# A change to a kernel

A Trainium2 kernel in Tile. Each change is traced through the code before it is run; then its result is given, and at the end why.

## The inputs

From the reference program:

~~~python
D_MODEL = 1024
BATCH = 1
SEQ = 512
DEPTH = 1
HEAD_DIM = 64
RMS_EPS = 1e-6
NEG_INF = -1e30
ATTN_SCALE = HEAD_DIM ** -0.5
POOL_WIDTH = 512
POOL_GROUPS = 4
POOL_GROUP_DIM = POOL_WIDTH // POOL_GROUPS
POOL_WINDOWS = (2, 4, 8, 16)
SWA_Q_HEADS = 8
SWA_KV_HEADS = 2
SWA_GROUP = SWA_Q_HEADS // SWA_KV_HEADS
SWA_WINDOW = 128
SWA_BLOCK = 128
SWA_WIDTH = SWA_Q_HEADS * HEAD_DIM
SWA_KV_WIDTH = SWA_KV_HEADS * HEAD_DIM
MOBA_HEADS = 8
MOBA_BLOCK = 256
MOBA_TOPK = 3
MOBA_Q_CHUNK = 64
MOBA_WIDTH = MOBA_HEADS * HEAD_DIM
N_BRANCH = 3
IN_SIZES = (POOL_WIDTH, POOL_WIDTH,
            SWA_WIDTH, SWA_KV_WIDTH, SWA_KV_WIDTH, SWA_WIDTH,
            MOBA_WIDTH, MOBA_WIDTH, MOBA_WIDTH, MOBA_WIDTH,
            N_BRANCH * D_MODEL)
IN_WIDTH = sum(IN_SIZES)
kernel_name = "hybrid_pool_swa_moba_gated_merge"
_drawn_inputs = setup_inputs
def setup_inputs(seed: int = 0) -> dict:
    key = jax.random.key(seed)
    ks = jax.random.split(key, 11)
    nrm = jax.random.normal
    x = nrm(ks[0], (BATCH, SEQ, D_MODEL), jnp.float32)
    norm_g = 1.0 + 0.05 * nrm(ks[1], (DEPTH, D_MODEL), jnp.float32)
    w_in = nrm(ks[2], (DEPTH, D_MODEL, IN_WIDTH), jnp.float32) * D_MODEL ** -0.5
    pool_w = nrm(ks[3], (DEPTH, POOL_GROUPS, POOL_GROUP_DIM, POOL_GROUP_DIM), jnp.float32) * POOL_GROUP_DIM ** -0.5
    pool_scale = 1.0 + 0.1 * nrm(ks[4], (DEPTH, POOL_WIDTH), jnp.float32)
    sink_logits = 0.5 * nrm(ks[5], (DEPTH, SWA_Q_HEADS), jnp.float32)
    w_proj_a = nrm(ks[6], (DEPTH, POOL_WIDTH, D_MODEL), jnp.float32) * POOL_WIDTH ** -0.5
    w_proj_b = nrm(ks[7], (DEPTH, SWA_WIDTH, D_MODEL), jnp.float32) * SWA_WIDTH ** -0.5
    w_proj_c = nrm(ks[8], (DEPTH, MOBA_WIDTH, D_MODEL), jnp.float32) * MOBA_WIDTH ** -0.5
    w_out = nrm(ks[9], (DEPTH, D_MODEL, D_MODEL), jnp.float32) * D_MODEL ** -0.5
    final_norm_g = 1.0 + 0.05 * nrm(ks[10], (D_MODEL,), jnp.float32)
    return {"x": x, "norm_g": norm_g, "w_in": w_in, "pool_w": pool_w, "pool_scale": pool_scale,
            "sink_logits": sink_logits, "w_proj_a": w_proj_a, "w_proj_b": w_proj_b,
            "w_proj_c": w_proj_c, "w_out": w_out, "final_norm_g": final_norm_g}
def setup_inputs(seed=0):
    import zlib
    import numpy as np
    out = dict(_drawn_inputs(seed))
    spreads = {}
    factors = {'sink_logits': 26.121}
    for name, (base, spread) in spreads.items():
        noise = np.random.default_rng([zlib.crc32(name.encode()), seed]).standard_normal(out[name].shape)
        drawn = base * np.exp(spread * noise) if base else spread * noise
        out[name] = __import__('jax').numpy.asarray(drawn.astype(out[name].dtype))
    for name, factor in factors.items():
        out[name] = (out[name] * factor).astype(out[name].dtype)
    return out
~~~

## The kernel

This version passes the check below.

~~~python
from contextlib import ExitStack
import concourse.bass as bass
import concourse.tile as tile
from concourse import mybir
from concourse._compat import with_exitstack
from concourse.masks import make_identity
F32 = mybir.dt.float32
F32R = mybir.dt.float32r
I32 = mybir.dt.int32
AF = mybir.ActivationFunctionType
OP = mybir.AluOpType
P = 128
D = 1024
S = 512
KT = D // P
NT = S // P
HD = 64
NEG = -1e30
BIG = 3e38
EPS = 1e-6
SCALE = HD ** -0.5
WINDOWS = (2, 4, 8, 16)
WIDTHS = (("ax", 512), ("az", 512), ("bq", 512), ("bk", 128), ("bv", 128), ("bz", 512),
          ("cq", 512), ("ck", 512), ("cv", 512), ("cz", 512), ("ga", D), ("gb", D), ("gc", D))
UNITS = ([("cq", i) for i in range(4)] + [(n, i) for i in range(4) for n in ("ck", "cv")]
         + [("bk", 0), ("bv", 0)] + [(n, i) for n in ("bq", "ax", "az", "bz", "cz") for i in range(4)])
TAIL = 3
def weight_blocks():
    blocks = [(u, 1024) for u in UNITS]
    late = []
    for j in range(KT):
        blocks.append((("ga", j), 1024))
        if late:
            blocks.append((("wo", late.pop()), 1024))
        blocks += [(("gb", j), 1024), (("gc", j), 1024), (("pab", j), 1024), (("pc", j), 512)]
        if j < KT - TAIL:
            late.append(j)
    blocks += [(("wo", j), 1024) for j in range(KT - TAIL, KT)]
    return blocks
@with_exitstack
def trunk(ctx: ExitStack, tc: tile.TileContext, a, out: bass.AP):
    nc = tc.nc
    pool = ctx.enter_context(tc.tile_pool(name="sb", bufs=1))
    psum = ctx.enter_context(tc.tile_pool(name="ps", bufs=2, space=bass.MemoryType.PSUM))
    ctx.enter_context(tc.manual_schedule())
    def const(name, shape, dt=F32):
        return pool.tile(shape, dt, name=name, tag=name, bufs=1)
    def t2(dt, name):
        return pool.tile([P, S], dt, name=name, tag="t2", bufs=40)
    def bank(tag, name):
        return psum.tile([P, 512], F32, name=name, tag=tag, bufs=2)
    blocks = weight_blocks()
    index = {name: n for n, (name, _) in enumerate(blocks)}
    raw_w, w_hi, w_lo = {}, {}, {}
    done = {"load": 0, "split": 0}
    def raw_tile(n):
        raw_w[n] = pool.tile([P, 1024], F32, name=f"wr{n}", tag="wr", bufs=4)
        return raw_w[n]
    def load_upto(n):
        while done["load"] <= min(n, len(blocks) - 1):
            m = done["load"]
            cols = blocks[m][1]
            nc.sync.dma_start(raw_tile(m)[:, :cols], a["w"][m][:, :cols])
            done["load"] += 1
    def parts_of(n):
        w_hi[n] = pool.tile([P, 1024], F32R, name=f"wh{n}", tag="wh", bufs=3)
        w_lo[n] = pool.tile([P, 1024], F32R, name=f"wl{n}", tag="wl", bufs=3)
    def split_cols(n, c):
        nc.scalar.copy(w_hi[n][:, c], raw_w[n][:, c])
        nc.vector.tensor_sub(w_lo[n][:, c], raw_w[n][:, c], w_hi[n][:, c].bitcast(F32))
    def split_upto(n):
        while done["split"] <= min(n, len(blocks) - 1):
            m = done["split"]
            parts_of(m)
            split_cols(m, slice(0, blocks[m][1]))
            done["split"] += 1
            load_upto(m + 4)
    def weights(name):
        n = index[name]
        split_upto(n + 2)
        return w_hi[n], w_lo[n]
    def split(src, name):
        hi, lo = t2(F32R, name + "h"), t2(F32R, name + "l")
        nc.scalar.copy(hi, src)
        nc.vector.tensor_sub(lo, src, hi.bitcast(F32))
        return hi, lo
    def mm3(ps, lh, ll, rh, rl, start, stop):
        nc.tensor.matmul(ps, lh, rh, start=start, stop=False)
        nc.tensor.matmul(ps, lh, rl, start=False, stop=False)
        nc.tensor.matmul(ps, ll, rh, start=False, stop=stop)
    g_sb = const("g_sb", [P, KT])
    nc.scalar.dma_start(g_sb, a["norm_g"])
    xT = [t2(F32, f"xT{k}") for k in range(KT)]
    for n in range(2):
        raw_tile(n)
    for k in range(KT):
        nc.sync.dma_start(xT[k], a["xT"][:, k, :])
        if k % 2 == 0:
            c = slice(k * P, (k + 2) * P)
            for n in range(2):
                nc.sync.dma_start(raw_w[n][:, c], a["w"][n][:, c])
    done["load"] = 2
    load_upto(3)
    xn = pool.tile([P, NT, D], F32, name="xn", tag="v", bufs=1, padded_shape=[P, 5, 1024])
    for t in range(NT):
        nc.sync.dma_start(xn[:, t, :], a["x"][t * P:(t + 1) * P, :])
    sink_sb = const("sink_sb", [P, 8])
    nc.gpsimd.dma_start(sink_sb, bass.AP(tensor=a["sink"].tensor, offset=a["sink"].offset, ap=[[0, P], [1, 8]]))
    psc_sb = const("psc_sb", [P, 4])
    nc.gpsimd.dma_start(psc_sb, a["pool_scale"])
    pw_raw = const("pw_raw", [P, 512])
    nc.gpsimd.dma_start(pw_raw, a["pool_w"])
    fg_sb = const("fg_sb", [P, D])
    nc.gpsimd.dma_start(fg_sb, bass.AP(tensor=a["fg"].tensor, offset=a["fg"].offset, ap=[[0, P], [1, D]]))
    ident = const("ident", [P, P])
    make_identity(nc, ident)
    mask_c = const("mask_c", [P, 512])
    nc.gpsimd.memset(mask_c, 0.0)
    nc.gpsimd.affine_select(out=mask_c[:, 384:], in_=mask_c[:, 384:], compare_op=OP.is_ge, fill=NEG,
                            base=0, pattern=[[-1, P]], channel_multiplier=1)
    mask_s = const("mask_s", [P, 256])
    nc.gpsimd.memset(mask_s, 0.0)
    nc.gpsimd.affine_select(out=mask_s[:, :P], in_=mask_s[:, :P], compare_op=OP.is_gt, fill=NEG,
                            base=0, pattern=[[1, P]], channel_multiplier=-1)
    nc.gpsimd.affine_select(out=mask_s[:, P:], in_=mask_s[:, P:], compare_op=OP.is_ge, fill=NEG,
                            base=0, pattern=[[-1, P]], channel_multiplier=1)
    count = const("count", [P, 16], I32)
    nc.gpsimd.iota(count, pattern=[[1, 16]], base=1, channel_multiplier=0)
    inv_count = const("inv_count", [P, 16])
    xg = []
    for n in range(2):
        parts_of(n)
    first = [bank("big", f"acc{n}") for n in range(2)]
    for k in range(KT):
        hi, lo = t2(F32R, f"xgh{k}"), t2(F32R, f"xgl{k}")
        if k % 2 == 0:
            for n in range(2):
                split_cols(n, slice(k * P, (k + 2) * P))
        nc.scalar.activation(hi, xT[k], AF.Copy, scale=g_sb[:, k:k + 1])
        nc.vector.scalar_tensor_tensor(lo, xT[k], g_sb[:, k:k + 1], hi.bitcast(F32),
                                       op0=OP.mult, op1=OP.subtract)
        xg.append((hi, lo))
        for n in range(2):
            c = slice(k * P, (k + 1) * P)
            mm3(first[n], w_hi[n][:, c], w_lo[n][:, c], hi, lo, k == 0, k == KT - 1)
    done["split"] = 2
    small = const("small", [P, 32])
    rstd = const("rstd", [P, NT])
    nscale = const("nscale", [P, NT])
    nsink = const("nsink", [P, 8])
    rstd_bc = const("rstd_bc", [P, S])
    hT = []
    def rsqrt_mean(dst, ss, v, s, t):
        nc.vector.tensor_scalar(v, ss, 1.0 / D, EPS, op0=OP.mult, op1=OP.add)
        nc.scalar.sqrt(s, v)
        nc.vector.reciprocal(s, s)
        nc.vector.tensor_mul(t, s, s)
        nc.vector.tensor_mul(t, t, v)
        nc.vector.tensor_scalar(t, t, -0.5, 1.5, op0=OP.mult, op1=OP.add)
        nc.vector.tensor_mul(dst, s, t)
    def norm_rows():
        for t in range(NT):
            junk = pool.tile([P, 1536], F32, name=f"junk{t}", tag="p", bufs=2)
            nc.scalar.activation(junk[:, :D], xn[:, t, :], AF.Square, accum_out=small[:, t:t + 1])
        rsqrt_mean(rstd, small[:, 0:4], small[:, 4:8], small[:, 8:12], small[:, 12:16])
        nc.vector.tensor_scalar_mul(nscale, rstd, -SCALE)
        nc.vector.tensor_scalar_mul(nsink, sink_sb, -1.0)
        nc.vector.tensor_copy(inv_count, count)
        nc.vector.reciprocal(inv_count, inv_count)
    def norm_bcast():
        ps = bank("T", "ps_bc")
        for t in range(NT):
            nc.tensor.transpose(ps[:, t * P:(t + 1) * P], rstd[:, t:t + 1].to_broadcast([P, P]), ident)
        nc.scalar.copy(rstd_bc, ps)
    def normed(k):
        tmp = t2(F32, f"ht{k}")
        nc.vector.scalar_tensor_tensor(tmp, xT[k], g_sb[:, k:k + 1], rstd_bc, op0=OP.mult, op1=OP.mult)
        hi, lo = const(f"hh{k}", [P, S], F32R), const(f"hl{k}", [P, S], F32R)
        nc.scalar.copy(hi, tmp)
        nc.vector.tensor_sub(lo, tmp, hi.bitcast(F32))
        hT.append((hi, lo))
    parts, full = {}, {}
    pw = []
    vt = []
    def evacuate(u, ps):
        kind, i = u
        if kind in ("cq", "ck", "bq", "bk"):
            parts[u] = split(ps, f"{kind}{i}")
        elif kind == "cz":
            if i == 0:
                for z in [(n, m) for n in ("az", "bz") for m in range(4)]:
                    nc.scalar.activation(full[z], full[z], AF.Silu)
            full[u] = t2(F32, f"{kind}{i}")
            nc.scalar.activation(full[u], ps, AF.Silu)
        else:
            full[u] = t2(F32, f"{kind}{i}")
            nc.scalar.copy(full[u], ps)
            if kind == "ax":
                pool_windows(i)
    def turn_v(u):
        src = full.pop(u)
        h = 2 * u[1] if u[0] == "cv" else 8
        ps = bank("T", f"ps_v{h}")
        for t in range(NT):
            nc.tensor.transpose(ps[:, t * P:(t + 1) * P], src[:, t * P:(t + 1) * P], ident)
        if not vt:
            vt.append(pool.tile([P, NT, 10, 2, HD], F32R, name="vt", tag="v", bufs=1))
        p4 = ps.rearrange("p (t h d) -> p t h d", t=NT, h=2)
        for n in range(2):
            hi, lo = vt[0][:, :, h + n, 0, :], vt[0][:, :, h + n, 1, :]
            nc.scalar.copy(hi, p4[:, :, n, :])
            nc.vector.tensor_sub(lo, p4[:, :, n, :], hi.bitcast(F32))
    def pool_windows(i):
        w = WINDOWS[i]
        x = full.pop(("ax", i))
        cur, n = x, 1
        while n < w:
            nxt = t2(F32, f"xs{i}_{n}")
            nc.gpsimd.tensor_copy(nxt[:, :n], cur[:, :n])
            nc.vector.tensor_add(nxt[:, n:], cur[:, n:], cur[:, :S - n])
            cur, n = nxt, 2 * n
        pooled = t2(F32, f"pooled{i}")
        nc.vector.scalar_tensor_tensor(pooled, cur, 1.0 / w, x, op0=OP.mult, op1=OP.subtract)
        e = w - 1
        nc.vector.tensor_mul(pooled[:, :e], cur[:, :e], inv_count[:, :e])
        nc.vector.tensor_sub(pooled[:, :e], pooled[:, :e], x[:, :e])
        parts["pooled", i] = split(pooled, f"po{i}")
    def pool_mix(i):
        if not pw:
            pw.extend(split(pw_raw, "pw"))
        ps = bank("PV", f"ps_mix{i}")
        c = slice(i * P, (i + 1) * P)
        mm3(ps, pw[0][:, c], pw[1][:, c], *parts["pooled", i], True, True)
        full["oa", i] = t2(F32, f"oa{i}")
        nc.scalar.activation(full["oa", i], ps, AF.Copy, scale=psc_sb[:, i:i + 1])
    heads = {}
    class Head:
        pass
    def head(s):
        if s not in heads:
            h = heads[s] = Head()
            h.moba = s < 8
            n = s if h.moba else s - 8
            h.block, par = divmod(n, 2)
            h.rows = slice(par * HD, (par + 1) * HD)
            h.low = par == 0
            h.sink = h.block + 4 * par
            h.v = n if h.moba else 8 + par
            h.q = parts["cq" if h.moba else "bq", h.block]
            h.k = parts[("ck", h.block) if h.moba else ("bk", 0)]
            h.p = pool.tile([P, 1536], F32, name=f"p{s}", tag="p", bufs=2)
            h.st = pool.tile([P, 16], F32, name=f"st{s}", tag="st", bufs=4)
            h.pt, h.o = {}, None
        return heads[s]
    def place(h, i):
        if h.moba:
            return 64 * i * (i + 1), (i + 1) * P, 0
        return 256 * i, P if i == 0 else 256, max(0, i - 1) * P
    def score(s, i):
        h = head(s)
        at, n, k0 = place(h, i)
        wide = max(n, 192)
        ps = bank("S", f"ps_s{s}_{i}")
        qc, kc = slice(i * P, (i + 1) * P), slice(k0, k0 + wide)
        mm3(ps[:, :wide], h.q[0][h.rows, qc], h.q[1][h.rows, qc], h.k[0][h.rows, kc], h.k[1][h.rows, kc],
            True, True)
        dst = h.p[:, at:at + n]
        if h.moba:
            mask, scale, least = mask_c[:, 512 - n:], nscale[:, i:i + 1], BIG
        else:
            mask, scale, least = mask_s[:, 256 - n:], -SCALE, nsink[:, h.sink:h.sink + 1]
        nc.vector.tensor_tensor_reduce(out=dst, in0=ps[:, :n], in1=mask, scale=scale, scalar=least,
                                       op0=OP.add, op1=OP.min, accum_out=h.st[:, i:i + 1])
        nc.scalar.activation(dst, dst, AF.Exp, bias=h.st[:, i:i + 1], scale=-1.0,
                             accum_out=h.st[:, 4 + i:5 + i])
        if i == NT - 1 and not h.moba:
            nc.scalar.activation(h.st[:, 8:12], h.st[:, 0:4], AF.Exp, bias=sink_sb[:, h.sink:h.sink + 1])
    def normalise(s):
        h = head(s)
        if not h.moba:
            nc.vector.tensor_add(h.st[:, 4:8], h.st[:, 4:8], h.st[:, 8:12])
        nc.vector.reciprocal(h.st[:, 12:16], h.st[:, 4:8])
        for i in range(NT):
            at, n, _ = place(h, i)
            dst = h.p[:, at:at + n]
            nc.vector.tensor_scalar_mul(dst, dst, h.st[:, 12 + i:13 + i])
    def turn(s, b):
        h = head(s)
        if h.moba:
            cells = ([(0, i) for i in range(4)], [(1, i) for i in range(1, 4)],
                     [(2, 2), (2, 3), None, (3, 3)])[b]
        else:
            cells = ([(0, 0), (0, 1), (2, 2), (2, 3)], [(1, 1), (1, 2), None, (3, 3)])[b]
        ps = bank("T", f"ps_t{s}_{b}")
        x, gap = 0, None
        for cell in cells:
            if cell is None:
                gap = x
                x += 64
                continue
            j, i = cell
            at, n, k0 = place(h, i)
            off = at + j * P - k0
            nc.tensor.transpose(ps[:, x:x + P], h.p[:, off:off + P], ident)
            x += P
        hi, lo = t2(F32R, f"pth{s}_{b}"), t2(F32R, f"ptl{s}_{b}")
        if gap is None:
            spans = [slice(0, x)]
        else:
            spans = [slice(0, gap), slice(gap + 64, x)]
            for t in (hi, lo):
                nc.gpsimd.memset(t[:, gap:gap + 64].bitcast(F32), 0.0)
        for c in spans:
            nc.scalar.copy(hi[:, c], ps[:, c])
            nc.vector.tensor_sub(lo[:, c], ps[:, c], hi[:, c].bitcast(F32))
        h.pt[b] = hi, lo
    def weigh(s, half):
        h = head(s)
        if h.moba:
            steps = [(0, 0, 0, 512, 0), (1, 1, 0, 384, 128), (2, 2, 0, 256, 256), (2, 3, 256, 192, 320)]
        else:
            steps = [(0, 0, 0, 256, 0), (0, 2, 256, 256, 256), (1, 1, 0, 256, 128), (1, 3, 256, 192, 320)]
        if h.o is None:
            h.o = bank("PV", f"ps_o{s}")
        for n in (0, 1) if half == 0 else (2, 3):
            b, j, x, w, q0 = steps[n]
            v = vt[0][:, j, h.v, :, :]
            for e in range(2):
                nc.tensor.matmul(h.o[:, q0:q0 + w], v, h.pt[b][e][:, x:x + w],
                                 start=n == 0 and e == 0, stop=n == 3 and e == 1)
        if half == 1:
            kind = "oc" if h.moba else "ob"
            if h.low:
                full[kind, h.block] = t2(F32, f"{kind}{h.block}")
            rest = t2(F32, f"rest{s}")
            nc.scalar.copy(rest[:HD, :], h.o[HD:, :])
            nc.vector.tensor_add(full[kind, h.block][h.rows, :], h.o[:HD, :], rest[:HD, :])
    todo = {}
    def at(chunk, f, *args):
        todo.setdefault(chunk, []).append((f, args))
    START, STEP = 43, 12
    chunk_of = {u: KT * n for n, u in enumerate(UNITS)}
    at(16, norm_rows)
    at(22, norm_bcast)
    for k in range(KT):
        at(23 + k, normed, k)
    for u in UNITS:
        if u[0] in ("cv", "bv"):
            at(chunk_of[u] + KT + 2, turn_v, u)
        if u[0] == "ax":
            at(chunk_of[u] + KT + 10, pool_mix, u[1])
    for s in range(16):
        c = START + STEP * s
        for i, d in enumerate((0, 2, 4, 5)):
            at(c + d, score, s, i)
        at(c + 10, normalise, s)
        for b, d in enumerate((7, 8, 9) if s < 8 else (7, 9)):
            at(c + STEP + d, turn, s, b)
        for half, d in enumerate((1, 3)):
            at(c + 2 * STEP + d, weigh, s, half)
    chunk = 16
    def tick():
        nonlocal chunk
        for f, args in todo.pop(chunk, ()):
            f(*args)
        chunk += 1
    for n in range(2):
        evacuate(UNITS[n], first[n])
    split_upto(3)
    for u in UNITS[2:]:
        src = xg if u[0] == "cq" else hT
        wh, wl = weights(u)
        ps = bank("big", f"acc_{u[0]}{u[1]}")
        for k in range(KT):
            c = slice(k * P, (k + 1) * P)
            if k == KT - 1 and u[0] != "cq":
                pass
            mm3(ps, wh[:, c], wl[:, c], *src[k], k == 0, k == KT - 1)
            if k == KT - 1:
                evacuate(u, ps)
            tick()
    assert not todo, sorted(todo)
    acc = pool.tile([P, NT, D], F32, name="acc", tag="v", bufs=1, padded_shape=[P, 5, 1024])
    for t in range(NT):
        nc.gpsimd.dma_start(acc[:, t, :], a["x"][t * P:(t + 1) * P, :])
    y = {}
    def gated(n, i):
        o, z = full["o" + n, i], full[n + "z", i]
        nc.vector.tensor_mul(o, o, z)
        y[n, i] = split(o, f"y{n}{i}")
    def gate(n, j, sig, m):
        wh, wl = weights(("g" + n, j))
        ps = bank("big", f"ps_g{n}{j}")
        for k in range(KT):
            c = slice(k * P, (k + 1) * P)
            mm3(ps, wh[:, c], wl[:, c], *hT[k], k == 0, k == KT - 1)
        nc.scalar.activation(sig[:, m * S:(m + 1) * S], ps, AF.Sigmoid)
    merged = {}
    def project(j, sig):
        m = t2(F32, f"m{j}")
        for b, n in enumerate("abc"):
            if b < 2:
                wh, wl = weights(("pab", j))
                at0 = b * 512
            else:
                wh, wl = weights(("pc", j))
                at0 = 0
            ps = bank("T", f"ps_p{n}{j}")
            for i in range(4):
                c = slice(at0 + i * P, at0 + (i + 1) * P)
                mm3(ps, wh[:, c], wl[:, c], *y[n, i], i == 0, i == 3)
            sg = sig[:, b * S:(b + 1) * S]
            if b == 0:
                nc.vector.tensor_mul(m, ps, sg)
            else:
                t = t2(F32, f"t{n}{j}")
                nc.vector.tensor_mul(t, ps, sg)
                nc.vector.tensor_add(m, m, t)
        merged[j] = split(m, f"mg{j}")
    turns = [0]
    def out_bank(name):
        turns[0] += 1
        return bank(("S", "PV")[turns[0] % 2], name)
    def project_out(j):
        wh, wl = weights(("wo", j))
        for t in range(NT):
            for hf in range(2):
                ps = out_bank(f"ps_y{j}_{t}{hf}")
                tc_, c = slice(t * P, (t + 1) * P), slice(hf * 512, (hf + 1) * 512)
                mm3(ps, merged[j][0][:, tc_], merged[j][1][:, tc_], wh[:, c], wl[:, c], True, True)
                nc.vector.tensor_add(acc[:, t, c], acc[:, t, c], ps)
    for j in range(KT):
        sig = pool.tile([P, 1536], F32, name=f"sig{j}", tag="p", bufs=2)
        gate("a", j, sig, 0)
        if j == 0:
            for i in range(4):
                gated("a", i)
        if 0 < j <= KT - TAIL:
            project_out(j - 1)
        gate("b", j, sig, 1)
        if j == 0:
            for i in range(4):
                gated("b", i)
        gate("c", j, sig, 2)
        if j == 0:
            for i in range(4):
                gated("c", i)
        project(j, sig)
    last = range(KT - TAIL, KT)
    wo = [weights(("wo", j)) for j in last]
    accs = {}
    def tail_mm(t, hf, js):
        tc_, c = slice(t * P, (t + 1) * P), slice(hf * 512, (hf + 1) * 512)
        if (t, hf) not in accs:
            accs[t, hf] = bank({0: "S", 1: "PV", 2: "T", 3: "big"}[t], f"ps_z{t}{hf}")
        for j in js:
            mm3(accs[t, hf], merged[j][0][:, tc_], merged[j][1][:, tc_], wo[j - last[0]][0][:, c],
                wo[j - last[0]][1][:, c], j == last[0], j == last[-1])
    ss = const("ss", [P, 32])
    def tail_half(t, hf):
        c = slice(hf * 512, (hf + 1) * 512)
        nc.vector.tensor_add(acc[:, t, c], acc[:, t, c], accs[t, hf])
        junk = pool.tile([P, 1536], F32, name=f"sq{t}{hf}", tag="p", bufs=2)
        nc.scalar.activation(junk[:, :512], acc[:, t, c], AF.Square, accum_out=ss[:, 8 * t + hf:8 * t + hf + 1])
    def tail_norm(t):
        col = [ss[:, 8 * t + n:8 * t + n + 1] for n in range(8)]
        nc.vector.tensor_add(col[2], col[0], col[1])
        rsqrt_mean(col[6], col[2], col[3], col[4], col[5])
        for hf in range(2):
            c = slice(hf * 512, (hf + 1) * 512)
            nc.vector.scalar_tensor_tensor(acc[:, t, c], acc[:, t, c], col[6], fg_sb[:, c],
                                           op0=OP.mult, op1=OP.mult)
            nc.sync.dma_start(out[t * P:(t + 1) * P, c], acc[:, t, c])
    for t, hf in ((0, 0), (0, 1), (1, 0), (1, 1)):
        tail_mm(t, hf, last[:-1])
    for t in range(NT):
        for hf in range(2):
            tail_mm(t, hf, last[-1:] if t < 2 else last)
            tail_half(t, hf)
        tail_norm(t)
def _layout(x, norm_g, w_in, pool_w, pool_scale, sink_logits, w_proj_a, w_proj_b, w_proj_c, w_out,
            final_norm_g):
    import numpy as np
    f = lambda v: np.asarray(v)
    x, w_in, w_out = f(x)[0], f(w_in)[0], f(w_out)[0]
    cols, o = {}, 0
    for n, width in WIDTHS:
        cols[n] = w_in[:, o:o + width]
        o += width
    def pairs(v, axis):
        s = list(v.shape)
        s[axis:axis + 1] = [2, 4, HD]
        return np.swapaxes(v.reshape(s), axis, axis + 1).reshape(v.shape)
    cols["bq"], cols["bz"] = pairs(cols["bq"], 1), pairs(cols["bz"], 1)
    proj = {"a": f(w_proj_a)[0], "b": pairs(f(w_proj_b)[0], 0), "c": f(w_proj_c)[0]}
    def block(w, j):
        k = w.shape[0] // P
        return w[:, j * P:(j + 1) * P].reshape(k, P, P).transpose(1, 0, 2).reshape(P, k * P)
    blocks = weight_blocks()
    w = np.zeros((len(blocks), P, 1024), x.dtype)
    for n, ((kind, j), width) in enumerate(blocks):
        if kind == "pab":
            w[n, :, :512], w[n, :, 512:] = block(proj["a"], j), block(proj["b"], j)
        elif kind == "pc":
            w[n, :, :512] = block(proj["c"], j)
        elif kind == "wo":
            w[n] = w_out[j * P:(j + 1) * P, :]
        else:
            w[n] = block(cols[kind], j)
    return {
        "x": x,
        "xT": x.T.reshape(KT, P, S).transpose(1, 0, 2),
        "norm_g": f(norm_g)[0].reshape(KT, P).T,
        "w": w,
        "pool_w": f(pool_w)[0].transpose(1, 0, 2).reshape(P, 512),
        "pool_scale": f(pool_scale)[0].reshape(4, P).T,
        "sink": f(sink_logits)[0],
        "fg": f(final_norm_g),
    }
def kernel(**inputs):
    import numpy as _np
    import concourse.bacc as _bacc
    import concourse.tile as _tile
    from concourse import mybir as _mybir
    from concourse.bass_utils import run_bass_kernel_spmd as _run
    nc = _bacc.Bacc("TRN2", target_bir_lowering=False, num_devices=1)
    arrays, args = {}, {}
    for name, v in _layout(**inputs).items():
        v = _np.ascontiguousarray(v)
        arrays[f"in_{name}"] = v
        args[name] = nc.dram_tensor(f"in_{name}", v.shape, _mybir.dt.from_np(v.dtype), kind="ExternalInput").ap()
    out = nc.dram_tensor("out_0", (S, D), _mybir.dt.float32, kind="ExternalOutput").ap()
    with _tile.TileContext(nc) as tc:
        trunk(tc, args, out)
    r = _run(nc, [arrays], core_ids=[0])
    return r.results[0]["out_0"].reshape(1, S, D)
~~~

## The check

Each version is built for the chip and then run in the instruction-level simulator with its race detector on. The run must end, and the outputs must be finite and agree with the reference within bounds. A version can fail by a data race, a semaphore race, a deadlock, NaN or inf, wrong values, a read of memory that it has not written, or a refusal by the build. The simulator fills memory that was never written with NaN and refuses most reads of bytes that still belong to an earlier tile. Tile gives a tile its slot at its first write; tiles of one tag take their slots in the order in which the code first writes them, while other ready work may be reordered; a deadlock over slots is found when the kernel is built.

## Change 1, to the kernel above

~~~diff
--- before.py
+++ after.py
@@ -22,8 +22,10 @@
 WINDOWS = (2, 4, 8, 16)
 WIDTHS = (("ax", 512), ("az", 512), ("bq", 512), ("bk", 128), ("bv", 128), ("bz", 512),
           ("cq", 512), ("ck", 512), ("cv", 512), ("cz", 512), ("ga", D), ("gb", D), ("gc", D))
-UNITS = ([("cq", i) for i in range(4)] + [(n, i) for i in range(4) for n in ("ck", "cv")]
-         + [("bk", 0), ("bv", 0)] + [(n, i) for n in ("bq", "ax", "az", "bz", "cz") for i in range(4)])
+UNITS = ([("cq", i) for i in range(4)] + [("ck", 0), ("ck", 1), ("cv", 0), ("cv", 1)]
+         + [("ck", 2), ("cv", 2), ("ck", 3), ("cv", 3), ("bk", 0), ("bv", 0)]
+         + [(n, i) for n in ("bq", "ax", "az", "bz", "cz") for i in range(4)])
+EARLY = 6
 TAIL = 3
 def weight_blocks():
     blocks = [(u, 1024) for u in UNITS]
@@ -42,11 +44,10 @@
     nc = tc.nc
     pool = ctx.enter_context(tc.tile_pool(name="sb", bufs=1))
     psum = ctx.enter_context(tc.tile_pool(name="ps", bufs=2, space=bass.MemoryType.PSUM))
-    ctx.enter_context(tc.manual_schedule())
     def const(name, shape, dt=F32):
         return pool.tile(shape, dt, name=name, tag=name, bufs=1)
     def t2(dt, name):
-        return pool.tile([P, S], dt, name=name, tag="t2", bufs=40)
+        return pool.tile([P, S], dt, name=name, tag="t2", bufs=35)
     def bank(tag, name):
         return psum.tile([P, 512], F32, name=name, tag=tag, bufs=2)
     blocks = weight_blocks()
@@ -108,10 +109,6 @@
     nc.gpsimd.dma_start(sink_sb, bass.AP(tensor=a["sink"].tensor, offset=a["sink"].offset, ap=[[0, P], [1, 8]]))
     psc_sb = const("psc_sb", [P, 4])
     nc.gpsimd.dma_start(psc_sb, a["pool_scale"])
-    pw_raw = const("pw_raw", [P, 512])
-    nc.gpsimd.dma_start(pw_raw, a["pool_w"])
-    fg_sb = const("fg_sb", [P, D])
-    nc.gpsimd.dma_start(fg_sb, bass.AP(tensor=a["fg"].tensor, offset=a["fg"].offset, ap=[[0, P], [1, D]]))
     ident = const("ident", [P, P])
     make_identity(nc, ident)
     mask_c = const("mask_c", [P, 512])
@@ -150,19 +147,21 @@
     nsink = const("nsink", [P, 8])
     rstd_bc = const("rstd_bc", [P, S])
     hT = []
-    def rsqrt_mean(dst, ss, v, s, t):
-        nc.vector.tensor_scalar(v, ss, 1.0 / D, EPS, op0=OP.mult, op1=OP.add)
-        nc.scalar.sqrt(s, v)
-        nc.vector.reciprocal(s, s)
-        nc.vector.tensor_mul(t, s, s)
-        nc.vector.tensor_mul(t, t, v)
-        nc.vector.tensor_scalar(t, t, -0.5, 1.5, op0=OP.mult, op1=OP.add)
-        nc.vector.tensor_mul(dst, s, t)
+    def rsqrt_of(dst, v, y, z):
+        nc.scalar.sqrt(y, v)
+        nc.vector.reciprocal(z, y)
+        nc.vector.scalar_tensor_tensor(z, z, v, y, op0=OP.mult, op1=OP.add)
+        nc.vector.reciprocal(dst, z)
     def norm_rows():
         for t in range(NT):
-            junk = pool.tile([P, 1536], F32, name=f"junk{t}", tag="p", bufs=2)
+            junk = pool.tile([P, 1280], F32, name=f"junk{t}", tag="p", bufs=2)
             nc.scalar.activation(junk[:, :D], xn[:, t, :], AF.Square, accum_out=small[:, t:t + 1])
-        rsqrt_mean(rstd, small[:, 0:4], small[:, 4:8], small[:, 8:12], small[:, 12:16])
+        nc.vector.tensor_scalar(small[:, 4:8], small[:, 0:4], 0.25 / D, 0.25 * EPS, op0=OP.mult, op1=OP.add)
+        nc.scalar.sqrt(small[:, 8:12], small[:, 4:8])
+        nc.vector.reciprocal(small[:, 12:16], small[:, 8:12])
+        nc.vector.tensor_mul(small[:, 12:16], small[:, 12:16], small[:, 4:8])
+        nc.vector.tensor_add(small[:, 12:16], small[:, 12:16], small[:, 8:12])
+        nc.vector.reciprocal(rstd, small[:, 12:16])
         nc.vector.tensor_scalar_mul(nscale, rstd, -SCALE)
         nc.vector.tensor_scalar_mul(nsink, sink_sb, -1.0)
         nc.vector.tensor_copy(inv_count, count)
@@ -185,7 +184,21 @@
     def evacuate(u, ps):
         kind, i = u
         if kind in ("cq", "ck", "bq", "bk"):
-            parts[u] = split(ps, f"{kind}{i}")
+            if kind == "ck" and UNITS.index(u) < EARLY:
+                scaled = t2(F32, f"{kind}{i}s")
+                nc.vector.tensor_mul(scaled, ps, rstd_bc)
+                ps = scaled
+            hi, lo = split(ps, f"{kind}{i}")
+            two = pool.tile([P, 2, S], F32R, name=f"{kind}{i}two", tag="two", bufs=7)
+            top, low = slice(0, HD), slice(HD, P)
+            if kind[1] == "q":
+                moves = ((top, 0, hi, top), (low, 0, lo, top), (low, 1, hi, low), (top, 1, lo, low))
+                parts[u] = two
+            else:
+                moves = ((top, 0, hi, top), (low, 0, hi, top), (low, 1, hi, low), (top, 1, hi, low))
+                parts[u] = two, lo
+            for to, side, src, of in moves:
+                nc.sync.dma_start(two[to, side, :].bitcast(F32), src[of, :].bitcast(F32))
         elif kind == "cz":
             if i == 0:
                 for z in [(n, m) for n in ("az", "bz") for m in range(4)]:
@@ -227,6 +240,8 @@
         parts["pooled", i] = split(pooled, f"po{i}")
     def pool_mix(i):
         if not pw:
+            pw_raw = t2(F32, "pw_raw")
+            nc.gpsimd.dma_start(pw_raw, a["pool_w"])
             pw.extend(split(pw_raw, "pw"))
         ps = bank("PV", f"ps_mix{i}")
         c = slice(i * P, (i + 1) * P)
@@ -241,14 +256,13 @@
             h = heads[s] = Head()
             h.moba = s < 8
             n = s if h.moba else s - 8
-            h.block, par = divmod(n, 2)
-            h.rows = slice(par * HD, (par + 1) * HD)
-            h.low = par == 0
-            h.sink = h.block + 4 * par
-            h.v = n if h.moba else 8 + par
+            h.block, h.par = divmod(n, 2)
+            h.rows = slice(h.par * HD, (h.par + 1) * HD)
+            h.sink = h.block + 4 * h.par
+            h.v = n if h.moba else 8 + h.par
             h.q = parts["cq" if h.moba else "bq", h.block]
             h.k = parts[("ck", h.block) if h.moba else ("bk", 0)]
-            h.p = pool.tile([P, 1536], F32, name=f"p{s}", tag="p", bufs=2)
+            h.p = pool.tile([P, 1280], F32, name=f"p{s}", tag="p", bufs=2)
             h.st = pool.tile([P, 16], F32, name=f"st{s}", tag="st", bufs=4)
             h.pt, h.o = {}, None
         return heads[s]
@@ -262,8 +276,8 @@
         wide = max(n, 192)
         ps = bank("S", f"ps_s{s}_{i}")
         qc, kc = slice(i * P, (i + 1) * P), slice(k0, k0 + wide)
-        mm3(ps[:, :wide], h.q[0][h.rows, qc], h.q[1][h.rows, qc], h.k[0][h.rows, kc], h.k[1][h.rows, kc],
-            True, True)
+        nc.tensor.matmul(ps[:, :wide], h.q[:, h.par, qc], h.k[0][:, h.par, kc], start=True, stop=False)
+        nc.tensor.matmul(ps[:, :wide], h.q[h.rows, h.par, qc], h.k[1][h.rows, kc], start=False, stop=True)
         dst = h.p[:, at:at + n]
         if h.moba:
             mask, scale, least = mask_c[:, 512 - n:], nscale[:, i:i + 1], BIG
@@ -330,7 +344,7 @@
                                  start=n == 0 and e == 0, stop=n == 3 and e == 1)
         if half == 1:
             kind = "oc" if h.moba else "ob"
-            if h.low:
+            if h.par == 0:
                 full[kind, h.block] = t2(F32, f"{kind}{h.block}")
             rest = t2(F32, f"rest{s}")
             nc.scalar.copy(rest[:HD, :], h.o[HD:, :])
@@ -338,7 +352,7 @@
     todo = {}
     def at(chunk, f, *args):
         todo.setdefault(chunk, []).append((f, args))
-    START, STEP = 43, 12
+    START, STEP = 60, 11
     chunk_of = {u: KT * n for n, u in enumerate(UNITS)}
     at(16, norm_rows)
     at(22, norm_bcast)
@@ -368,13 +382,11 @@
         evacuate(UNITS[n], first[n])
     split_upto(3)
     for u in UNITS[2:]:
-        src = xg if u[0] == "cq" else hT
+        src = xg if UNITS.index(u) < EARLY else hT
         wh, wl = weights(u)
         ps = bank("big", f"acc_{u[0]}{u[1]}")
         for k in range(KT):
             c = slice(k * P, (k + 1) * P)
-            if k == KT - 1 and u[0] != "cq":
-                pass
             mm3(ps, wh[:, c], wl[:, c], *src[k], k == 0, k == KT - 1)
             if k == KT - 1:
                 evacuate(u, ps)
@@ -383,6 +395,10 @@
     acc = pool.tile([P, NT, D], F32, name="acc", tag="v", bufs=1, padded_shape=[P, 5, 1024])
     for t in range(NT):
         nc.gpsimd.dma_start(acc[:, t, :], a["x"][t * P:(t + 1) * P, :])
+    fg_sb = [t2(F32, f"fg{n}") for n in range(2)]
+    for n in range(2):
+        nc.gpsimd.dma_start(fg_sb[n], bass.AP(tensor=a["fg"].tensor, offset=a["fg"].offset + n * 512,
+                                              ap=[[0, P], [1, 512]]))
     y = {}
     def gated(n, i):
         o, z = full["o" + n, i], full[n + "z", i]
@@ -394,7 +410,8 @@
         for k in range(KT):
             c = slice(k * P, (k + 1) * P)
             mm3(ps, wh[:, c], wl[:, c], *hT[k], k == 0, k == KT - 1)
-        nc.scalar.activation(sig[:, m * S:(m + 1) * S], ps, AF.Sigmoid)
+        sig.append(t2(F32, f"sig{n}{j}"))
+        nc.scalar.activation(sig[m], ps, AF.Sigmoid)
     merged = {}
     def project(j, sig):
         m = t2(F32, f"m{j}")
@@ -409,7 +426,7 @@
             for i in range(4):
                 c = slice(at0 + i * P, at0 + (i + 1) * P)
                 mm3(ps, wh[:, c], wl[:, c], *y[n, i], i == 0, i == 3)
-            sg = sig[:, b * S:(b + 1) * S]
+            sg = sig[b]
             if b == 0:
                 nc.vector.tensor_mul(m, ps, sg)
             else:
@@ -430,7 +447,7 @@
                 mm3(ps, merged[j][0][:, tc_], merged[j][1][:, tc_], wh[:, c], wl[:, c], True, True)
                 nc.vector.tensor_add(acc[:, t, c], acc[:, t, c], ps)
     for j in range(KT):
-        sig = pool.tile([P, 1536], F32, name=f"sig{j}", tag="p", bufs=2)
+        sig = []
         gate("a", j, sig, 0)
         if j == 0:
             for i in range(4):
@@ -457,27 +474,30 @@
             mm3(accs[t, hf], merged[j][0][:, tc_], merged[j][1][:, tc_], wo[j - last[0]][0][:, c],
                 wo[j - last[0]][1][:, c], j == last[0], j == last[-1])
     ss = const("ss", [P, 32])
+    prod = {}
     def tail_half(t, hf):
         c = slice(hf * 512, (hf + 1) * 512)
+        col = [ss[:, 8 * t + n:8 * t + n + 1] for n in range(8)]
         nc.vector.tensor_add(acc[:, t, c], acc[:, t, c], accs[t, hf])
-        junk = pool.tile([P, 1536], F32, name=f"sq{t}{hf}", tag="p", bufs=2)
-        nc.scalar.activation(junk[:, :512], acc[:, t, c], AF.Square, accum_out=ss[:, 8 * t + hf:8 * t + hf + 1])
-    def tail_norm(t):
-        col = [ss[:, 8 * t + n:8 * t + n + 1] for n in range(8)]
-        nc.vector.tensor_add(col[2], col[0], col[1])
-        rsqrt_mean(col[6], col[2], col[3], col[4], col[5])
-        for hf in range(2):
-            c = slice(hf * 512, (hf + 1) * 512)
-            nc.vector.scalar_tensor_tensor(acc[:, t, c], acc[:, t, c], col[6], fg_sb[:, c],
-                                           op0=OP.mult, op1=OP.mult)
-            nc.sync.dma_start(out[t * P:(t + 1) * P, c], acc[:, t, c])
+        junk = pool.tile([P, 1280], F32, name=f"sq{t}{hf}", tag="p", bufs=2)
+        nc.scalar.activation(junk[:, :512], acc[:, t, c], AF.Square, accum_out=col[hf])
+        prod[hf] = t2(F32, f"yo{t}{hf}")
+        nc.vector.tensor_mul(prod[hf], acc[:, t, c], fg_sb[hf])
+        if hf == 0:
+            nc.vector.tensor_scalar(col[2], col[0], 0.25 / D, 0.25 * EPS, op0=OP.mult, op1=OP.add)
+            return
+        nc.vector.tensor_scalar(col[3], col[1], 0.25 / D, col[2], op0=OP.mult, op1=OP.add)
+        rsqrt_of(col[6], col[3], col[4], col[5])
+        nc.scalar.activation(prod[0], prod[0], AF.Copy, scale=col[6])
+        nc.sync.dma_start(out[t * P:(t + 1) * P, :512], prod[0])
+        nc.vector.tensor_scalar_mul(prod[1], prod[1], col[6])
+        nc.sync.dma_start(out[t * P:(t + 1) * P, 512:], prod[1])
     for t, hf in ((0, 0), (0, 1), (1, 0), (1, 1)):
         tail_mm(t, hf, last[:-1])
     for t in range(NT):
         for hf in range(2):
             tail_mm(t, hf, last[-1:] if t < 2 else last)
             tail_half(t, hf)
-        tail_norm(t)
 def _layout(x, norm_g, w_in, pool_w, pool_scale, sink_logits, w_proj_a, w_proj_b, w_proj_c, w_out,
             final_norm_g):
     import numpy as np
~~~

### Trace

1. The hunks, in order.
 - `UNITS` becomes cq0-3, ck0, ck1, cv0, cv1, ck2, cv2, ck3, cv3, bk, bv, then five groups of four; `EARLY = 6` is new.
 - `manual_schedule()` goes; tag `t2` drops from 40 to 35 slots.
 - The constants `pw_raw` and `fg_sb` go; both return as `t2` tiles.
 - `rsqrt_mean` becomes `rsqrt_of` and an inline chain; `p` shrinks from 1536 to 1280 columns.
 - `evacuate` scales the early ck units, and DMAs halves into a new tag `two`, 7 slots of [P, 2, S].
 - `score` uses two matmuls; `h.low` becomes `h.par`.
 - `START, STEP = 60, 11`; `src` is chosen by `EARLY`.
 - `sig` is three `t2` tiles; the tail multiplies by `fg_sb[hf]` into `yo` tiles and stores those.

2. Does the stacked product equal the old three products? For q, side 0 holds hi of rows 0-63 on top and lo of the same rows below; side 1 holds hi of rows 64-127 in the low half and their lo on top. For k, both halves of side 0 are hi of rows 0-63, and both of side 1 are hi of rows 64-127. So `h.q[:, h.par, qc]` against `h.k[0][:, h.par, kc]` sums hi·hi + lo·hi over 128 rows. The second matmul takes `h.q[h.rows, h.par, qc]`: rows 0-63 of side 0 are hi, and so are rows 64-127 of side 1. With `h.k[1][h.rows, kc]` it adds hi·lo. These are the same three terms, with equal start rows in both operands, start on the first and stop on the second.

3. Is each byte of `two` written before a read? Four moves cover (top,0), (low,0), (low,1) and (top,1), each [64, 512]. Both sides are bitcast to F32, so no cast arises; the Trainium skill's DMA page ties casts to GpSimd and says a float32r destination always casts, which the bitcasts avoid. All four halves are written by Tile-tracked DMAs, and the matmul waits for them.

4. Early ck: is the normalisation right, and is `rstd_bc` ready? ck0 is unit 4, chunks 32-39, and ck1 ends at 47. `norm_bcast` is at 22, so `rstd_bc` is written earlier. `xg` lacks rstd, which is one value per token, that is per column of ps; `tensor_mul(scaled, ps, rstd_bc)` supplies it with a single PSUM input. cq still gets rstd through `nscale`. cv0 is unit 6, from chunk 48; `hT` is complete at 30. Index 6 is not below `EARLY`, so it reads `hT`. Closed.

5. Schedule keys. Head 0 scores at 60, after ck0 (39). Head 4 scores at 104; ck2 is unit 8, done at 71. Head 6 scores at 126; ck3 is unit 10, done at 87. Head 8 scores at 148; bk is done at 103 and bq0-3 at 119, 127, 135, 143. V turns land at 58, 66, 82, 98, 114; the weighs of heads 0, 2, 4, 6, 8 start at 83, 105, 127, 149, 171. Head 15's last weigh is at 225+25 = 250, and 34 units give chunks to 271, so `assert not todo` holds. Turns at c+18..c+20 follow normalise at c+10 and precede weigh at c+23. p of head s is last read at c+20, and head s+2 starts at c+22: two slots suffice. The moba row ends at 768+512 = 1280, exactly the tile.

6. Can `two` run out with 7 slots? At 71, cq0-3, ck0, ck1, ck2 fill all seven. The eighth, ck3, comes at 87; head 1's last score is at 71+5 = 76, freeing cq0 and ck0. At 103 bk joins after head 3's last score at 98: cq2, cq3, ck2, ck3, bk. At 119 bq0 makes six, as head 5 ends at 120. At 135 there are cq3, ck3, bk, bq0-2: six. At 143 head 7 has ended (142). No cycle.

7. Can `t2` run out at 35? Early: 8 xT + 16 xg, then a cq pair and a temporary, below 30. In the attention phase the lo parts of k (at most 5), up to 6 pt tiles, the outputs and the pooling temporaries stay well below 35. Around chunk 239: az 4, bz 4, oa 4, oc 4, ob 4, plus pt tiles. After chunk 271: 24 gate/output tiles and 2 fg. Each `gated` adds two and frees two; with three sigs the transient is 31. At j = 7: 24 y, 2 fg, 4 merged (j = 5, 6), 3 sig, m = 34. By the time t of branch b is written, the a parts of y and their sig have had their last use. `project_out(4)` at j = 5 releases merged 4. The last split of m comes after many y are dead. The tail holds 6 merged, 2 fg and a few `yo`. The peak of 34 fits.

8. Space, per partition in bytes: t2 35×2048 = 71680; wr 16384; wh and wl 24576; v 20480; p 10240; two 28672; st 256; hh/hl 32768; ident 512; mask_c 2048; mask_s 1024; rstd_bc 2048; the small constants, padded to 32, 576. The sum is 211264. The skill's SBUF page leaves about 208 KiB = 212992 after the DMA scratch. That leaves about 1,600 bytes: it fits narrowly. PSUM stays at four tags of two banks.

9. Without `manual_schedule`, could accumulation break? In SWA `weigh`, the second matmul writes columns 256-511 of a bank whose bits the first one, with start, cleared. The PSUM page warns that a later start would clear the bank. Only the n = 0, e = 0 matmul carries start, it is first in code, both read `h.pt[0]` and `vt`, and two TensorE writes in one bank keep queue order. Slots within each tag are taken in code order, so the counts of steps 6 and 7 remain the limit.

10. The arithmetic of the norm. v = V/4 and y = s/2 with s ≈ √V; v/y + y = V/(2s) + s/2, one Newton step for √V, and the reciprocal gives rstd. The inline chain does the same on columns 4-15. In the tail, col[2] = 0.25·c0/D + 0.25·EPS is written at hf = 0, and col[3] adds 0.25·c1/D at hf = 1. Scalar operands are [P, 1] fp32 or immediates, both allowed on the Vector engine. `rsqrt_of` is the only helper called; no call to `rsqrt_mean` or `tail_norm` is left.

11. Late tiles. `pw_raw` is filled by DMA before `split`; `fg_sb[n]` reads offset n·512 with 512 columns, matching hf. `prod[0]` and `prod[1]` are scaled before their own stores. `sig[m]` is appended in the order a, b, c, and `sig[b]` follows it. `junk` uses 1024 or 512 of its 1280 columns.

12. Weighing: no fault was found. The riskiest new access is the K = 128 read of `two`, closed by the four moves that fill every half. The remaining risk is room: about 1,600 bytes of SBUF and one spare `t2` slot at j = 7. The forecast is a pass.

Verdict before the run: it passes the check (chance of passing: 83 in 100).

### Result

The version passed the check.

## Why change 1 passed

A near version was refused by the build:

~~~text
ValueError: only gpsimd can initiate dmas that cast (dtypes that differ, or float32r to float32r), but attempted to cast in_=AP(tensor=Tile(name='cq0h_230', shape=VecI64([128, 512]), dtype=dt.float32r, base_partition=0, manual_sbuf_range=None, manual_base_name=None, donated_from=None), offset=0, ap=[[512, 64], [1, 512]], const_val=None, runtime_checks=(), dep_tracking_offset=None) to out=AP(tensor=Tile(name='cq0two_234', shape=VecI64([128, 2, 512]), dtype=dt.float32r, base_partition=0, manual_sbuf_range=None, manual_base_name=None, donated_from=None), offset=0, ap=[[1024, 64], [1, 512]], const_val=None, runtime_checks=(), dep_tracking_offset=None)
  line 554, in kernel: trunk(tc, args, out)
[cut]
~~~

From that version to this one:

~~~diff
--- before.py
+++ after.py
@@ -48,5 +48,5 @@
         return pool.tile(shape, dt, name=name, tag=name, bufs=1)
     def t2(dt, name):
-        return pool.tile([P, S], dt, name=name, tag="t2", bufs=36)
+        return pool.tile([P, S], dt, name=name, tag="t2", bufs=35)
     def bank(tag, name):
         return psum.tile([P, 512], F32, name=name, tag=tag, bufs=2)
@@ -199,5 +199,5 @@
                 parts[u] = two, lo
             for to, side, src, of in moves:
-                nc.sync.dma_start(two[to, side, :], src[of, :])
+                nc.sync.dma_start(two[to, side, :].bitcast(F32), src[of, :].bitcast(F32))
         elif kind == "cz":
             if i == 0:
~~~

The move into `two` could most easily have broken. `hi`, `lo` and `two` are float32r, and the moves start on `nc.sync`. The passing line is `nc.sync.dma_start(two[to, side, :].bitcast(F32), src[of, :].bitcast(F32))`, so both sides are plain float32 and nothing is cast.

The near version wrote `nc.sync.dma_start(two[to, side, :], src[of, :])`. The build refused it at `cq0h_230` to `cq0two_234`: "only gpsimd can initiate dmas that cast (dtypes that differ, or float32r to float32r)". The message states the deciding rule; the Trainium skill's DMA page agrees, since a float32r source is read as float32 and a float32r destination always casts.

The values hold as well. For q, a side of `two` stacks hi and lo of one head; for k it holds hi twice. The K = 128 matmul gives hi·hi + lo·hi, and the second matmul with `h.k[1][h.rows, kc]` adds hi·lo, the old three terms. Four moves fill every half of `two`.

The near version also had `bufs=36` for `t2`. By the trace's byte count that is 213312 against about 212,800, about 500 over; the message shows nothing of it (not run).

The trace in hindsight. Step 3 decided it: it checked the `bitcast(F32)` pair against the casting rule that the near version broke. One detail of step 9 is false: the second matmul (n = 0, e = 1) writes columns 0-255 again, and columns 256-511 are first written by the third (n = 1, e = 0); its conclusion stands, since only n = 0, e = 0 carries start. Recounted: 34 units end at chunk 271; head 15's last weigh is at 250; `two` fills its seven slots at 71 and frees `cq0` and `ck0` after 76, before `ck3` at 87; `t2` peaks at 24 + 2 + 4 + 3 + 1 = 34; SBUF sums to 211264, leaving about 1,600.

Step 9 does not rest on unseen scheduling: two TensorE writes in one bank of one tile keep queue order, so the start matmul stays first in its bank without `manual_schedule()`. The pass settles the SBUF room and the slot doubts for this build in the simulator; the chip was not run.

To carry over. When a change adds DMAs between float32r tiles on a queue other than GpSimd, check that both sides are bitcast to float32, since float32r to float32r counts as a cast.
